# A change to a kernel

A Trainium2 kernel in raw Bass. Each change is traced through the code before it is run; then its result is given, and at the end why.

## The inputs

From the reference program:

~~~python
D_MODEL = 1024
BATCH = 1
SEQ = 512
DEPTH = 2
CHUNK = 64
N_A_LAYERS = DEPTH // 2
N_B_LAYERS = DEPTH - N_A_LAYERS
SSM_EXPAND = 2
D_INNER = SSM_EXPAND * D_MODEL
SSM_HEAD_DIM = 64
SSM_HEADS = D_INNER // SSM_HEAD_DIM
SSM_GROUPS = 8
SSM_HEADS_PER_GROUP = SSM_HEADS // SSM_GROUPS
D_STATE = 128
D_CONV = 4
CONV_DIM = D_INNER + 2 * SSM_GROUPS * D_STATE
D_IN_PROJ = 2 * D_INNER + 2 * SSM_GROUPS * D_STATE + SSM_HEADS
DT_MIN = 1e-3
DT_MAX = 1e-1
SB_HEADS = 16
SB_HEAD_DIM = D_MODEL // SB_HEADS
SB_WIDTH = SB_HEADS * SB_HEAD_DIM
Q_BLOCK = 128
D_FF = 4 * D_MODEL
DEEPNORM_ALPHA = (2 * DEPTH) ** 0.25
DEEPNORM_BETA = (8 * DEPTH) ** -0.25
LN_EPS = 1e-5
RMS_EPS = 1e-5
DEPTH_2 = 1
HEAD_DIM = 64
RWKV_HEADS = 8
RWKV_WIDTH = RWKV_HEADS * HEAD_DIM
ATT_HEADS = 8
ATT_WIDTH = ATT_HEADS * HEAD_DIM
IDX_HEADS = 8
IDX_DIM = 64
DECAY_RANK = 64
AAA_RANK = 64
GATE_RANK = 128
MAX_TOPK = 256
ROPE_THETA = 10000.0
D_FF_2 = ((8 * D_MODEL // 3 + 255) // 256) * 256
def setup_inputs(seed=0):
    out = dict(first_inputs(seed))
    for name, value in second_inputs(seed + 1).items():
        if name != "x":
            out[name + "_2"] = value
    return out
def setup_inputs(seed=0):
    import zlib
    import numpy as np
    out = dict(_drawn_inputs(seed))
    spreads = {}
    factors = {'ssm_conv_b': 2.854, 'k_k_2': 46.237, 'k_a_2': 2.833, 'lnx_g_2': 3.516, 'lnx_b_2': 24.234}
    for name, (base, spread) in spreads.items():
        noise = np.random.default_rng([zlib.crc32(name.encode()), seed]).standard_normal(out[name].shape)
        drawn = base * np.exp(spread * noise) if base else spread * noise
        out[name] = __import__('jax').numpy.asarray(drawn.astype(out[name].dtype))
    for name, factor in factors.items():
        out[name] = (out[name] * factor).astype(out[name].dtype)
    return out
~~~

## The kernel

This version passes the check below. Parts that the changes do not touch are left out, as marked.

~~~python
import itertools
import math
from contextlib import ExitStack
from dataclasses import dataclass
import numpy as np
import concourse.bass as bass
from concourse import mybir
F32 = mybir.dt.float32
F32R = mybir.dt.float32r
ALU = mybir.AluOpType
ACT = mybir.ActivationFunctionType
AX_X = mybir.AxisListType.X
P = 128
SEQ = 512
NT = SEQ // P
D = 1024
KD = D // P
WIDE = 512
# ... lines 19 to 24 left out
BANKS = 8
# ... lines 26 to 41 left out
RW = 512
# ... lines 43 to 48 left out
NHP = NHEAD // 2
DECAY_UNIT = math.exp(-0.5)
# ... lines 51 to 63 left out
class Gemm:
# ... lines 65 to 82 left out
        self.count = kit.tiles - self.tile0
# ... lines 84 to 86 left out
    def tensor(self, pe, x, after=None, norm=None):
# ... lines 88 to 104 left out
    def part(self, pe, x, i, tile, n, blocks, from_block=0):
# ... lines 106 to 109 left out
        for b, m in order:
# ... lines 111 to 118 left out
            for k in range(nk):
                xk = x(k0 + k)
                pairs = ((w.high, xk.high), (w.low, xk.high), (w.high, xk.low))
                for q, (wp, xp) in enumerate(pairs):
                    first = b == 0 and k == 0 and q == 0
# ... lines 124 to 172 left out
    def halves(self, pe, x, n, blocks, norm):
        kit = self.kit
        half = SEQ // 2
        for s in range(2):
            norm.wait_read(pe, 2 * s + 1)
            cols = slice(s * half, (s + 1) * half)
            for b, (k0, nk) in enumerate(blocks):
# ... lines 180 to 183 left out
                for m in range(n // P):
# ... lines 185 to 188 left out
                    for k in range(nk):
                        xk = x(k0 + k)
                        for q, (wp, xp) in enumerate(((w.high, xk.high), (w.low, xk.high), (w.high, xk.low))):
                            first = b == 0 and k == 0 and q == 0
# ... lines 193 to 204 left out
    def wait_tile(self, eng, n):
        eng.wait_ge(self.kit.tile_ready, self.tile0 + n + 1)
        return self.kit.psum[:, self.bank(n), :]
    def wait_free(self, eng, n):
        eng.wait_ge(self.kit.tile_free, self.tile0 + n + 1)
class Project:
    def __init__(self, kit, w, k_tiles, k_from=0, by_column=None, tail=TAIL, after=None, attend=None):
        self.kit, self.by_column, self.after, self.attend = kit, by_column, after, attend
# ... lines 213 to 217 left out
        self.count = 2 * NT
# ... lines 219 to 255 left out
    def tensor(self, pe, x, before=None, norm=None):
        kit = self.kit
        i = self.chunk0
        core = self.by_column
# ... lines 260 to 304 left out
    def wait_tile(self, eng, i):
        eng.wait_ge(self.kit.tile_ready, self.tile0 + i + 1)
        return self.kit.psum[:, self.bank(i), :]
    def wait_free(self, eng, i):
        eng.wait_ge(self.kit.tile_free, self.tile0 + i + 1)
class Chain:
    def __init__(self, eng, sem):
        self.eng, self.sem, self.n = eng, sem, 0
    def __call__(self, ins):
        self.n += 1
        ins.then_inc(self.sem, 1)
        self.eng.wait_ge(self.sem, self.n)
    def mark(self, ins):
        self.n += 1
        ins.then_inc(self.sem, 1)
# ... lines 320 to 322 left out
class Kit:
    def __init__(self, nc, ctx):
        self.nc, self.ctx = nc, ctx
        self.chunks, self.chunk_over, self.tiles, self.parts_used = [], [], 0, 0
        self.psum = self.tensor_psum("psum", [P, BANKS, WIDE])
# ... lines 328 to 337 left out
        self.tile_ready = self.sem("tile_ready")
        self.tile_free = self.sem("tile_free")
# ... lines 340 to 346 left out
    def tensor_sb(self, name, shape, dtype=F32):
        return self.ctx.enter_context(self.nc.sbuf_tensor(name, shape, dtype))
    def split_chunks(self, pool, upto):
        for i in range(self.split_done, min(upto, len(self.chunks))):
# ... lines 351 to 357 left out
            for k in range(nk):
                low = pool.tensor_tensor(part.low[:, k, 0:n], raw[:, k, :], part.high[:, k, 0:n].bitcast(F32), ALU.subtract)
# ... lines 360 to 363 left out
    def tensor_psum(self, name, shape):
        return self.ctx.enter_context(self.nc.psum_tensor(name, shape, F32))
# ... lines 366 to 369 left out
    def sem(self, name):
        return self.ctx.enter_context(self.nc.semaphore(name))
# ... lines 372 to 375 left out
def add_tiles(dve, m, gemm, scale):
# ... lines 377 to 382 left out
    gemm.wait_free(dve, gemm.count - 1)
class Norm:
# ... lines 385 to 390 left out
        self.both = mode == "ln+rms"
# ... lines 392 to 400 left out
    def turn(self, pe, t):
        pe.wait_ge(self.s_norm, self.tok0 + t + 1)
        for j in range(2):
            bank = self.gemm.bank(2 * t + j)
            for q in range(4):
                mm = pe.transpose(self.kit.psum[:, bank, q * P:(q + 1) * P],
                                  self.unit[:, t, (4 * j + q) * P:(4 * j + q + 1) * P], self.m.ident[:, :])
            mm.then_inc(self.s_tr, 1)
# ... lines 409 to 412 left out
    def low_parts(self, dve, t):
        m = self.m
        for j in range(2):
# ... lines 416 to 420 left out
            else:
                for q in range(4):
                    ins = dve.scalar_tensor_tensor(out=low[:, q], in0=ps[:, q], scalar=m.col(self.gain, 4 * j + q),
                                                   in1=high[:, q].bitcast(F32), op0=ALU.mult, op1=ALU.subtract)
                ins.then_inc(self.s_tf, 1)
# ... lines 426 to 451 left out
    def vector(self, dve):
        m = self.m
        step = self.kit.vector_chain(dve)
        for t in range(NT):
# ... lines 456 to 459 left out
            if self.mode in ("ln", "ln+rms"):
# ... lines 461 to 463 left out
                ins = dve.scalar_tensor_tensor(out=ht, in0=ht, scalar=r, in1=m.rows[:, 1, :], op0=ALU.mult, op1=ALU.add)
# ... lines 465 to 474 left out
            elif self.mode == "rms":
                r = self.inverse(dve, step, t, 0)
                ins = dve.tensor_scalar(m.unit[:, t, :], ht, r, None, ALU.mult)
            else:
                r = self.inverse(dve, step, t, 0)
                if t == NT - 1:
                    ins = dve.scalar_tensor_tensor(out=ht[:, 0:WIDE], in0=ht[:, 0:WIDE], scalar=r, in1=m.rows[:, 0, 0:WIDE],
                                                   op0=ALU.mult, op1=ALU.mult)
                    ins.then_inc(self.s_norm, 1)
                    ins = dve.scalar_tensor_tensor(out=ht[:, WIDE:D], in0=ht[:, WIDE:D], scalar=r, in1=m.rows[:, 0, WIDE:D],
                                                   op0=ALU.mult, op1=ALU.mult)
                else:
                    ins = dve.scalar_tensor_tensor(out=ht, in0=ht, scalar=r, in1=m.rows[:, 0, :], op0=ALU.mult, op1=ALU.mult)
            if self.both:
                continue
            ins.then_inc(self.s_norm, 1)
# ... lines 491 to 494 left out
    def scalar(self, act):
        m = self.m
        def root(t):
# ... lines 498 to 500 left out
            if self.both:
# ... lines 502 to 510 left out
                act.activation(m.unit[:, t, :], m.h[:, t, :], ACT.Copy, scale=m.rstd[:, t:t + 1]).then_inc(self.s_norm, 1)
        def high(t):
            if self.final is not None:
                return
            for j in range(2):
# ... lines 516 to 518 left out
                if not self.rms:
                    ins = act.activation(dst, ps, ACT.Copy)
                else:
                    for q in range(4):
                        ins = act.activation(dst[:, q], ps[:, q], ACT.Copy, scale=m.col(self.gain, 4 * j + q))
                ins.then_inc(self.s_high, 1)
# ... lines 525 to 533 left out
    def rows(self, act, gain, bias=None):
        act.dma_start(self.m.rows[:, 0, :], gain.partition_broadcast(P)).then_inc(self.s_rows, 16)
        if bias is not None:
            act.dma_start(self.m.rows[:, 1, :], bias.partition_broadcast(P)).then_inc(self.s_rows, 16)
# ... lines 538 to 578 left out
def mlp(nc, kit, m, w1, w2, tag, mode="ln", eps="ln", gain=None):
# ... lines 580 to 582 left out
    before = kit.norm
# ... lines 584 to 595 left out
    def scalar(act):
        norm.rows(act, *m.ln_rows[tag])
        for n in range(2 * HALF):
# ... lines 599 to 605 left out
            if n == HALF:
                act.wait_ge(kit.tile_ready, down[0].tile0 + down[0].count)
# ... lines 608 to 627 left out
def load_parameters(m, a, sp):
    at = 0
    for name, n in ROWS:
        sp.dma_start(m.par_rows[at:at + n, 0, :], a[name].rearrange("(r c) -> r c", c=P)).then_inc(m.parameter_rows_landed, 16)
# ... lines 632 to 660 left out
def mamba_in(nc, kit, m, a):
# ... lines 662 to 684 left out
    PARAMETERS, TURNED_DT, SUMS = 2 * NT + 1, 2 * NT + 2, 2 * NT + 3
# ... lines 686 to 709 left out
    def last_start(pe, t):
        if t == 1:
            pe.wait_ge(s_tf, TURNED)
        else:
            g1.wait_free(pe, g1.count - NT + (-2, None, 0, 2)[t])
# ... lines 715 to 720 left out
    def tensor(pe):
# ... lines 722 to 755 left out
        def turn(n):
            pe.wait_ge(s_silu, n + 1)
            if n < 2:
                pe.wait_ge(s_dt, SPLIT_SUMS)
            else:
                pe.wait_ge(s_tf, n - 1)
            for c in range(NT):
                mm = pe.transpose(kit.psum[:, BK + n % 2, c * P:(c + 1) * P], tile(n)[:, c * P:(c + 1) * P],
                                  m.ident[:, :])
            mm.then_inc(s_tr, 1)
# ... lines 766 to 788 left out
        first = g0.stream(pe, m.x_tile, 1)
# ... lines 790 to 793 left out
        for j in range(len(g1.parts)):
            at = [11, 12, 14, 15] if j == 0 else [4, 7, 10, 13]
# ... lines 796 to 859 left out
    def scalar(act):
# ... lines 861 to 865 left out
        def time_steps():
            act.wait_ge(s_par, LANDED)
            act.activation(m.head_rows[:, 1, :], m.head_rows[:, 1, :], ACT.Exp).then_inc(s_exp, 1)
# ... lines 869 to 871 left out
            act.activation(m.dt_abs[:, :, :], m.dt_abs[:, :, :], ACT.Exp, scale=-1.0).then_inc(s_exp, 1)
            act.wait_ge(s_exp, 2)
            act.activation(m.dt_abs[:, :, :], m.dt_abs[:, :, :], ACT.Ln, bias=m.one).then_inc(s_exp, 1)
            act.wait_ge(s_xt, SUMS)
            cs, end = kit.psum[:, 7, 0:P], kit.psum[:, 7, P:2 * P]
            act.activation(m.cs_cols[:, :, :].rearrange("p a b -> p (a b)"), cs, ACT.Copy)
            act.activation(m.ecs[:, :, :].rearrange("p a b -> p (a b)"), cs, ACT.Exp)
            act.activation(m.eend[:, :, :].rearrange("p a b -> p (a b)"), end, ACT.Exp).then_inc(s_exp, 1)
            act.activation(m.sums_r, kit.psum[0:2 * SSM_HEADS, 6, :], ACT.Copy).then_inc(s_exp, 1)
            act.wait_ge(s_dt, TO_END)
            act.activation(m.wend[:, :, :], m.wend[:, :, :], ACT.Exp).then_inc(s_exp, 1)
# ... lines 883 to 915 left out
class StateSpaceCore:
    PART = 2 * NT
    STEPS = NT * SSM_GROUPS
    GW = HPG * 64
    SUMS, DECAYS, OUTPUTS, TURNS = 1, 3, 5, 7
    AHEAD, LONGER = 6, (1, 3, 4, 8, 12, 15, 19, 22, 26, 29)
    CONVOLVED = {1: 1, 3: 2, 4: 3}
    LAST_SILU = 6
    def __init__(self, nc, kit, m, a):
# ... lines 925 to 930 left out
        for j in range(SSM_GROUPS // 2):
            at = [i for i in range(self.STEPS) if self.AHEAD + sum(self.pieces[:i + 1]) >= 4 * NT * (j + 2)]
# ... lines 933 to 963 left out
    def turn(self, pe, k):
        kit, m = self.kit, self.m
        pe.wait_ge(self.s_norm, 2 * NT * (k // NT + 1))
        if k >= 1:
            pe.wait_ge(self.s_yl, k)
        for c in range(NT):
            mm = pe.transpose(kit.psum[:, self.TURNS, c * P:(c + 1) * P], m.y[:, c, k * P:(k + 1) * P], m.ident[:, :])
        mm.then_inc(self.s_tr, 1)
    def start(self, pe, t, n):
        if n == 0:
            self.g.wait_free(pe, self.g.count - NT + t)
# ... lines 975 to 985 left out
    def between(self, pe, n, b, t):
        left = [k for i in range(self.STEPS, self.STEPS + 2 * NT) for k in self.turns(i)]
        at = 2 * b + t // 2 if n == 0 and t % 2 == 1 else None
        late = [0] + list(range(5, 9))
        assert len(left) == len(late)
        if at in late:
# ... lines 992 to 1053 left out
    def scalar(self, act):
        kit, m = self.kit, self.m
        def exp(i):
            c, g = self.split(i)
            act.wait_ge(self.s_dec, i + 1)
            for r in range(HPG):
                h = g * HPG + r
                fall = kit.psum[:, self.DECAYS, r * P:(r + 1) * P]
                ins = act.activation(fall, fall, ACT.Relu, bias=m.cs_cols[:, c, h:h + 1], scale=-1.0)
            ins.then_inc(self.s_fall, 1)
# ... lines 1064 to 1083 left out
        def inverse(j):
            r = m.gstd[:, :, 2 * j:2 * j + 2]
            act.wait_ge(self.s_ss, 2 * NT * (j + 1))
            act.activation(r, m.gss[:, :, 2 * j:2 * j + 2], ACT.Ln, bias=m.eps["rms"], scale=1.0 / self.GW).then_inc(self.s_rms, 1)
            act.wait_ge(self.s_rms, 2 * j + 1)
            act.activation(r, r, ACT.Exp, scale=-0.5).then_inc(self.s_rms, 1)
        def normalise(j):
            act.wait_ge(self.s_rms, 2 * j + 2)
            for t in range(NT):
                for g in (2 * j, 2 * j + 1):
                    act.activation(self.x(t, g), self.x(t, g), ACT.Copy, scale=m.gstd[:, t, g:g + 1]).then_inc(self.s_norm, 1)
# ... lines 1095 to 1120 left out
    def gpsimd(self, pool):
        kit, m = self.kit, self.m
        def weigh(i):
# ... lines 1124 to 1127 left out
            ins = pool.tensor_tensor(self.by_head(m.xdt[:, i % 2, :]), x, over(m.dt[:, c, self.heads(g)], 64), ALU.mult)
            if c < NT - 1:
                ins = pool.tensor_tensor(self.by_head(m.xw[:, i % 2, :]), x, over(m.wend[:, c, self.heads(g)], 64), ALU.mult)
            ins.then_inc(self.s_xw, 1)
# ... lines 1132 to 1144 left out
    def vector(self, dve):
# ... lines 1146 to 1152 left out
        def fold(i):
            c, g = self.split(i)
            y, s = self.x(c, g), m.state[:, g % 2, :]
            yb, new = kit.psum[:, self.OUTPUTS, :], kit.psum[:, self.SUMS, P:P + self.GW]
            dve.wait_ge(self.s_y, i + 1)
            if c == 0:
                dve.tensor_copy(s, new).then_inc(self.s_new, 1)
            elif c < NT - 1:
                dve.wait_ge(self.s_new, self.states(i - 1))
                st(dve.tensor_tensor(self.by_head(s), self.by_head(s), over(m.eend[:, c, self.heads(g)], 64), ALU.mult))
                dve.tensor_tensor(s, s, new, ALU.add).then_inc(self.s_new, 1)
# ... lines 1164 to 1195 left out
def mamba_core(nc, kit, m, a):
    m.core = StateSpaceCore(nc, kit, m, a)
    return m.core.tensor, m.core.vector, m.core.scalar, m.core.gpsimd
def sb_project(nc, kit, m, a):
    gq = Gemm(kit, a["sb_w_q"], KD, 0, D, True)
    gk = Gemm(kit, a["sb_w_k"], KD, 0, D, True)
    gv = Gemm(kit, a["sb_w_v"], KD, 0, D, False)
    before, m.sb_values = kit.norm, gv
# ... lines 1204 to 1213 left out
    def shift(act, n, pieces=range(3)):
        b, at = n % NT, cols(n)
        gv.wait_free(act, n)
        for piece in pieces:
            lo, hi, to = ((0, 112, 1), (112, P - 1, 113), (P - 1, P, 0))[piece]
            if piece < 2 or b < NT - 1:
                act.dma_start(m.vStep[to:to + hi - lo, b + piece // 2, at], m.vTok[lo:hi, b, at]).then_inc(s_vs[n // NT], 16)
    def tensor(pe):
# ... lines 1222 to 1228 left out
        for u in range(3):
            go_on(NT)
            gv.wait_free(pe, NT - 1)
            m.attend.logits(pe, u)
        go_on(NT)
    def scalar(act):
# ... lines 1235 to 1240 left out
        for n in range(gv.count):
# ... lines 1242 to 1244 left out
            ps = gv.wait_tile(act, n)
# ... lines 1246 to 1260 left out
def sb_attend(nc, kit, m, a):
# ... lines 1262 to 1277 left out
    def block(b):
        return slice(b * P, (b + 1) * P)
# ... lines 1280 to 1294 left out
    def tensor(pe):
        def turn(u):
            pe.wait_ge(s_w, u + 1)
            if u >= 1:
                pe.wait_ge(s_c, u)
            else:
                m.sb_values.wait_free(pe, 2 * NT - 1)
            for s in range(2):
                for b in range(UNITS[u][1] + 1):
                    mm = pe.transpose(kit.psum[:, TURNED + s, block(b)], keep(u)[:, s, block(b)], m.ident[:, :])
            mm.then_inc(s_t, 1)
# ... lines 1306 to 1325 left out
    def sigmoids(act, u):
        act.wait_ge(s_z, 2 * u + 2)
        act.activation(keep(u), logit_banks(u), ACT.Sigmoid, scale=-1.0).then_inc(s_k, 1)
# ... lines 1329 to 1346 left out
    def vector(dve):
        def survive(u):
            dve.wait_ge(s_k, u + 1)
            n = width(u)
            for s in range(2):
                x = keep(u)[:, s][:, ::-1]
                ins = dve.tensor_tensor_scan(x, x, m.future[:, SEQ - n:][:, ::-1], 1.0, ALU.mult, ALU.max)
            ins.then_inc(s_w, 1)
# ... lines 1355 to 1365 left out
    def bank_free(pe, bank):
        at = (bank - base) % BANKS
        if at < NT:
            pe.wait_ge(s_k, U)
        elif at < NT + 2:
            pe.wait_ge(s_c, U)
        else:
            pe.wait_ge(s_of, PAIRS - 1 + (at - NT - 2))
# ... lines 1374 to 1388 left out
def second_front(nc, kit, m, a):
# ... lines 1390 to 1396 left out
    gv = Gemm(kit, w_in, KD, 8 * P, RW, True, banks=NT, by_tile=True)
    before = kit.norm
    WIDE_ROWS = [12, 13, 4, 5, 6, 7, 0, 1, 2, 3, 8, 9, 10, 11]
    STEPS = NT * NHEAD
# ... lines 1401 to 1417 left out
    s_sh = kit.sem("shift_own_part_ready")
# ... lines 1419 to 1429 left out
    s_lin = kit.sem("lora_inputs_ready")
    s_lo = kit.sem("preparation_products_ready")
    s_act = kit.sem("preparation_products_read")
    s_kk = kit.sem("key_squares_ready")
    s_ki = kit.sem("key_norm_inverse_ready")
# ... lines 1435 to 1440 stand in the diff
        return slice(s * 64, (s + 1) * 64)
    def score(t):
        at = t * (t + 1) // 2 * P
        return m.score[:, at:at + (t + 1) * P]
    def bias(t):
        at = t * (t + 1) // 2 * P
        return m.bias_r[:, at:at + (t + 1) * P]
# ... lines 1448 to 1455 left out
    def tensor(pe):
        qkv = ga.stream(pe, m.x_tile)
        wide = itertools.chain(*(g.stream(pe, m.x_tile) for g in (gl, gk, gr, gv)))
# ... lines 1459 to 1461 left out
        def turn_narrow():
            gj.wait_free(pe, 0)
            for t in range(NT):
                mm = pe.transpose(kit.psum[:, 5, t * NARROW:(t + 1) * NARROW], m.kidx[0:NARROW, block(t)],
# ... lines 1466 to 1483 left out
        def index_pair(p):
# ... lines 1485 to 1489 left out
            for s in range(2):
                pe.matmul(kit.psum[:, 4 + (2 * p + s) % 4, 0:n], m.idxF[half(s), hp, block(t)], m.kidx[half(s), 0:n],
# ... lines 1492 to 1505 left out
        def logits(p):
# ... lines 1507 to 1511 left out
            for s in range(2):
                pe.matmul(kit.psum[:, 4 + s, 0:n], m.attq[half(s), hp, block(t)], m.attk[half(s), hp, 0:n],
# ... lines 1514 to 1516 left out
            for s in range(2):
                pe.matmul(kit.psum[:, 4 + s, 0:n], m.ident_r[:, :], bias(t), start=False, stop=True).then_inc(s_lg, 1)
        def turn(i):
            t = pair(i // 2)[0]
            pe.wait_ge(s_sc, i + 1)
            if i >= 1:
                pe.wait_ge(s_tc, i)
            for b in range(t + 1):
                mm = pe.transpose(kit.psum[:, 6, block(b)], m.prob[:, i % 4, block(b)], m.ident[:, :])
            mm.then_inc(s_pt, 1)
        def out(p):
# ... lines 1528 to 1531 left out
            for b in range(t + 1):
                for s in range(2):
                    mm = pe.matmul(kit.psum[half(s), 7, 0:P], m.vT[:, b, (2 * hp + s) * 64:(2 * hp + s + 1) * 64],
                                   m.probT[:, s, block(b)], start=(b == 0), stop=(b == t), skip_group_check=True)
# ... lines 1536 to 1588 left out
    def scalar(act):
# ... lines 1590 to 1596 left out
        def copy_index(t):
            act.wait_ge(s_tr, 2 * t + 2)
            ps = kit.psum[:, 4 + (2 * t) % 4, :]
            act.activation(m.idxF[:, :, block(t)], ps.rearrange("p (q c) -> p q c", q=4), ACT.Copy).then_inc(s_tf, 1)
# ... lines 1601 to 1603 left out
            act.activation(m.kidx[64:P, block(t)], ps[64:P, P:2 * P], ACT.Copy).then_inc(s_tf, 1)
# ... lines 1605 to 1610 left out
        def copy_qk(t):
            for j in range(2):
# ... lines 1613 to 1615 left out
                if j == 0:
                    act.activation(m.attq[:, :, block(t)], ps, ACT.Copy, scale=HD ** -0.5).then_inc(s_qf, 1)
                else:
                    act.activation(m.attk[:, :, block(t)], ps, ACT.Copy).then_inc(s_qf, 1)
        def own_part(n):
            f = WIDE_ROWS[n]
            act.wait_ge(kit.tile_ready, gl.tile0 + n + 1)
            ps = kit.psum[:, (gl.tile0 - gl.phase0 + n) % NT, :]
            act.activation(m.rwF[:, f, :], ps, ACT.Copy, scale=m.rest_mu[:, f:f + 1]).then_inc(s_sh, 1)
        def exp(i):
# ... lines 1626 to 1629 left out
            act.activation(m.prob[:, i % 4, 0:n], kit.psum[:, 4 + i % 2, 0:n], ACT.Exp, bias=m.nmax[:, i % 4, :],
# ... lines 1631 to 1639 left out
        def normalise(p):
            n = pair(p)[2]
            act.wait_ge(s_inv, p + 1)
            for s in range(2):
                x = m.prob[:, (2 * p + s) % 4, 0:n]
                act.activation(x, x, ACT.Copy, scale=m.prec[:, s, :]).then_inc(s_sc, 1)
        def sparse_out(p):
            t, hp, n = pair(p)
            act.wait_ge(s_o, p + 1)
            act.activation(m.ybF[:, hp, block(t)], kit.psum[:, 7, 0:P], ACT.Copy).then_inc(s_yc, 1)
        for n in range(gi.count):
# ... lines 1651 to 1673 left out
        own_part(0)
        own_part(1)
        for p in range(PAIRS + 2):
# ... lines 1677 to 1687 left out
            for n in landed(p):
                own_part(n)
        act.wait_ge(kit.tile_free, gl.tile0 + 2)
        act.activation(m.rwF[0:64, 12, :], m.rwF[0:64, 12, :], ACT.Tanh).then_inc(s_lin, 1)
        act.activation(m.rwF[:, 13, :], m.rwF[:, 13, :], ACT.Sigmoid).then_inc(s_lin, 1)
        own_part(10)
        for t in range(NHP):
            act.wait_ge(s_lo, 2 * t + 1)
            act.activation(m.sg[:, t, :], kit.psum[:, 4 + (2 * t) % 4, :], ACT.Sigmoid, bias=m.col("w0", t)).then_inc(s_act, 1)
            act.wait_ge(s_lo, 2 * t + 2)
            act.activation(m.aF[:, t, :], kit.psum[:, 4 + (2 * t + 1) % 4, :], ACT.Sigmoid, bias=m.col("a0", t))\
               .then_inc(s_act, 1)
# ... lines 1700 to 1716 stand in the diff
            pool.wait_ge(s_acc, (t + 1) * NHEAD)
            last = score(t)[:, t * P:]
            pool.affine_select(out=last, in_=last, compare_op=ALU.is_ge, fill=FUTURE,
                               base=0, pattern=[[-1, P]], channel_multiplier=1).then_inc(s_fut, 1)
        cut_pair_masks(kit, m, pool)
        kit.split_chunks(pool, gv.last_chunk)
    def vector(dve):
# ... lines 1724 to 1746 left out
        def choose(t, rounds=ROUNDS, first=True, last=True):
            sc, wk = score(t), m.work[:, 0:(t + 1) * P]
            if first:
# ... lines 1750 to 1752 left out
            else:
                if first:
# ... lines 1755 to 1762 left out
            dve.tensor_scalar(bias(t), sc, -FAR, FAR, ALU.mult, ALU.add).then_inc(s_bias, 1)
        def shift(n):
            f = WIDE_ROWS[n]
            dve.wait_ge(s_sh, n + 1)
            p, ps = m.rwF[:, f, :], kit.psum[:, (gl.tile0 - gl.phase0 + n) % NT, :]
# ... lines 1768 to 1774 left out
        def inverse(p):
            dve.wait_ge(s_p, 2 * p + 2)
            rows = slice((2 * p) % 4, (2 * p) % 4 + 2)
# ... lines 1778 to 1787 left out
        for i in range(STEPS):
# ... lines 1789 to 1791 left out
            elif i >= 2 * NHEAD:
# ... lines 1793 to 1801 left out
        for p in range(PAIRS + 2):
# ... lines 1803 to 1807 left out
            elif p < 12:
# ... lines 1809 to 1814 left out
        for t in range(NHP):
            k, kk = m.rwF[:, 4 + t, :], m.kkF[:, t, :]
            step(dve.tensor_scalar(kk, k, m.col("k_k", t), None, ALU.mult))
            dve.tensor_tensor(m.sqF[:, t, :], kk, kk, ALU.mult).then_inc(s_kk, 1)
        def decay_sums(t):
            k, ae = m.rwF[:, 4 + t, :], m.tmpF[:, 0, :]
            dve.wait_ge(s_act, 2 * t + 2)
            step(dve.tensor_scalar(ae, m.aF[:, t, :], -1.0, m.col("k_a", t), ALU.add, ALU.mult))
            dve.scalar_tensor_tensor(out=k, in0=ae, scalar=1.0, in1=k, op0=ALU.add, op1=ALU.mult)
            cs, sg = m.cs[t], m.sg[:, t, :]
            for c in range(NT):
                step.mark(dve.tensor_tensor_scan(cs[:, block(c)], m.ones[:, :], sg[:, block(c)], 0.0, ALU.mult, ALU.add))
            step.wait()
            ends = cs.rearrange("p (c l) -> p c l", l=P)[:, :, P - 1]
            dve.tensor_scalar(m.mid[:, 0, t, :], ends, DECAY_UNIT / 2, None, ALU.mult)
            dve.tensor_scalar(m.mid[:, 1, t, :], ends, -DECAY_UNIT / 2, None, ALU.mult)
            dve.tensor_tensor(sg, cs, sg, ALU.subtract).then_inc(s_ds, 1)
# ... lines 1832 to 1834 left out
        dve.wait_ge(s_act, 2 * NHP + 1)
        step(dve.tensor_scalar(m.by_head[:, :], m.by_head[:, :], 1e-12, None, ALU.max))
        dve.reciprocal(m.by_head[:, :], m.by_head[:, :]).then_inc(s_ki, 1)
        decay_sums(NHP - 1)
        def key_norm(t):
# ... lines 1840 to 1860 stand in the diff
    s_tr = kit.sem("chunk_turn_read")
    s_ne = kit.sem("near_products_ready")
    s_kb = kit.sem("near_products_copied")
    s_fc = kit.sem("far_products_copied")
    s_pr = kit.sem("pair_products_ready")
# ... lines 1866 to 1884 left out
    def rows(g):
        return slice(g * 64, g * 64 + 64)
# ... lines 1887 to 1890 left out
    def level_part(c, at):
        a0 = level_banks(c)[0]
        return kit.psum[:, a0:a0 + 2, at:at + 256].rearrange("p g (q c) -> p g q c", q=NHP)
    def cell(c, at, u, h):
        a0, col = level_banks(c)[0] + u // NHP, at + (u % NHP) * 64
        return kit.psum[rows(h), a0, col:col + 64]
    def side(u, h):
        return h if u < NHP else 1 - h
    ORDER = [(u + NHP * far, h) for u in range(NHP) for far in range(2) for h in range(2)]
    def level_banks(c):
        return 2 * (c % 2), 2 * (c % 2) + 1
    def near_half(c, n):
        a0 = level_banks(c)[0]
        return kit.psum[:, a0:a0 + 2, 256 * n:256 * n + 256].rearrange("p g (q c) -> p g q c", q=NHP)
    def far_half(g):
        return kit.psum[64:P, 4 + 3 * g, 0:256].rearrange("p (q c) -> p q c", q=NHP)
    def groups(ap):
        return ap.rearrange("p (g q) c -> p g q c", g=2)
    def cut_near(n):
# ... lines 1910 to 1917 left out
    def block(c, h=None):
        if h is None:
            return slice(c * P, (c + 1) * P)
        return slice(c * P + h * 64, c * P + h * 64 + 64)
    def head(h):
        return slice(h * 64, (h + 1) * 64)
    kap = lambda g, q, blk: m.kkF[rows(g), q, blk]
    rho = lambda g, q, blk: m.rwF[rows(g), q, blk]
    bet = lambda g, q, blk: m.aF[rows(g), q, blk]
# ... lines 1927 to 1947 stand in the diff
                        for g in range(2):
                            mm = pe.matmul(near_half(c, n)[rows(h), g, q], left(g, q, block(c, h)),
                                           right(g, q, block(c, h)), start=True, stop=True)
            mm.then_inc(s_ne, 1)
        def far(c):
            pe.wait_ge(s_tr, 4 * c + 4)
            for q in range(NHP):
                for g in range(2):
                    mm = pe.matmul(far_half(g)[:, q], kap(g, q, block(c, 1)), bet(g, q, block(c, 0)),
                                   start=True, stop=True)
            mm.then_inc(s_ne, 1)
        def pairs(c, n):
            if n == 0:
                pe.wait_ge(s_tr, 4 * c + 3)
            elif n == 1:
# ... lines 1963 to 1966 left out
            for q in range(NHP):
                for g in range(2):
                    mm = pe.matmul(quad(PAIR_BANKS[n][g])[:, q], left(g, q, block(c)), right(g, q, block(c)),
# ... lines 1970 to 1987 left out
        def level_x(c, lv):
# ... lines 1989 to 1991 left out
            for u, h in ORDER:
                if lv < LAST or h == 0:
                    at = rows(side(u, h))
                    mm = pe.matmul(cell(c, 256, u, h), m.Yc[s][at, u, :], m.U[s][at, u, :], start=True, stop=True)
# ... lines 1996 to 2052 left out
        def outputs(c):
# ... lines 2054 to 2062 left out
            for q in range(NHP if c > 0 else 0):
                for g in range(2):
                    mm = pe.matmul(quad(7)[rows(g), q], m.S[d][rows(g), q, :], rho(g, q, block(c)), start=False,
                                   stop=True, skip_group_check=True)
            mm.then_inc(s_y, 1)
        for k in range(NT + 1):
# ... lines 2069 to 2075 stand in the diff
                level_x(k - 1, 4)
            if new:
                far(k)
                pairs(k, 0)
            if old:
                level_y(k - 1, 4)
            if new:
# ... lines 2083 to 2085 left out
            if new:
# ... lines 2087 to 2090 left out
            if new:
# ... lines 2092 to 2094 left out
            if new:
# ... lines 2096 to 2099 left out
            if new:
# ... lines 2101 to 2103 left out
            if new:
# ... lines 2105 to 2108 left out
            if new:
# ... lines 2110 to 2112 left out
            if new:
# ... lines 2114 to 2116 left out
            if new:
# ... lines 2118 to 2120 left out
    def scalar(act):
        def copies(c):
# ... lines 2123 to 2125 left out
            for n, dst in enumerate((m.kapC, m.betC, m.gamC, m.vC)):
                act.wait_ge(s_tt, 4 * c + n + 1)
                act.activation(dst[d][:, :], kit.psum[:, 4 + n, :], ACT.Copy).then_inc(s_tr, 1)
        def far(c):
            act.wait_ge(s_ne, 2 * c + 2)
            for g in range(2):
                ins = act.activation(groups(m.farL[c % 2][rows(1)])[:, g], far_half(g), ACT.Copy)
            ins.then_inc(s_fc, 1)
# ... lines 2134 to 2141 left out
        def diagonal(c):
# ... lines 2143 to 2147 left out
            for h in range(2):
                ins = act.activation(full[rows(h), :, rows(h)], m.Xc[s][rows(h)], ACT.Copy)
            ins.then_inc(s_xf, 1)
# ... lines 2151 to 2155 left out
        def corrections(c):
            act.wait_ge(s_z, 3 * c + 3)
            sa = m.SA[:, :].rearrange("p (q g d) -> p q g d", g=2, d=64)
            for g in range(2):
                ins = act.activation(sa[:, :, g, :], kit.psum[:, 5 + g, 0:NHP * 64].rearrange("p (q d) -> p q d", d=64),
                                     ACT.Copy, scale=-1.0)
            ins.then_inc(s_sa, 1)
        def outputs(c):
            act.wait_ge(s_y, c + 1)
            act.activation(m.yaF[:, :, block(c)], quad(7), ACT.Copy).then_inc(s_yc, 1)
        for k in range(NT + 1):
            new, old = k < NT, k >= 1
            if old:
                level_u(k - 1, 4)
            if new:
# ... lines 2171 to 2174 left out
            if new:
# ... lines 2176 to 2178 left out
            if new:
# ... lines 2180 to 2182 left out
            if new:
# ... lines 2184 to 2186 left out
            if new:
# ... lines 2188 to 2190 left out
            if new:
# ... lines 2192 to 2194 left out
            if new:
# ... lines 2196 to 2198 left out
            if new:
# ... lines 2200 to 2202 left out
    def gpsimd(pool):
        def level(c, lv):
            s = c % 2
            if lv == 1:
                pool.wait_ge(s_kb, c + 1)
            else:
                pool.wait_ge(s_u[s], product(c, lv - 1))
# ... lines 2210 to 2215 stand in the diff
            new, old = k < NT, k >= 1
            if old:
                level(k - 1, 4)
            if new:
                level(k, 1)
            if old:
                level(k - 1, 5)
            if new:
                level(k, 2)
            if new:
                level(k, 3)
    def vector(dve):
        step = kit.vector_chain(dve)
        def near(c):
            s = c % 2
            dve.wait_ge(s_ne, 2 * c + 1)
            if c >= 2:
                dve.wait_ge(s_lm[s], mask(c, 0))
            dve.tensor_copy(groups(m.kb[s]), near_half(c, 0)).then_inc(s_kb, 1)
        def near_x(c):
            s = c % 2
# ... lines 2237 to 2242 stand in the diff
            d = c % 2
            dve.wait_ge(s_pr, 3 * c + n + 1)
            if c >= 2 and n == 0:
                dve.wait_ge(s_y, c - 1)
# ... lines 2247 to 2261 left out
        def new_state(c):
            dve.wait_ge(s_n, c + 1)
            old, s = m.S[c % 2][:, :, :], m.S[(c + 1) % 2][:, :, :]
            new = kit.psum[:, 6, 0:NHP * 64].rearrange("p (q d) -> p q d", d=64)
            if c > 0:
                ins = dve.tensor_tensor(s, old, new, ALU.add)
            else:
                ins = dve.tensor_copy(s, new)
            ins.then_inc(s_st, 1)
            dve.wait_ge(s_st, 2 * c + 1)
            step(dve.tensor_tensor(s, s, over(m.emid[:, c, :], 64), ALU.mult))
            dve.tensor_tensor(s, s, over(m.emid[:, c + 1, :], 64), ALU.mult).then_inc(s_st, 1)
# ... lines 2274 to 2284 stand in the diff
                level_x(k - 1, 5)
# ... lines 2286 to 2291 stand in the diff
                level_x(k, 2)
                level_x(k, 3)
            if 1 <= k < NT:
                new_state(k - 1)
    return tensor, vector, scalar, gpsimd
def finish_merge(nc, kit, m, a):
# ... lines 2298 to 2325 left out
    SUMS, BONUS, SQUARES, GATE, SPREAD = (NHP * n for n in range(5))
    def bank(n):
        return kit.psum[:, 5 + n % 3, :]
    def tensor(pe):
# ... lines 2330 to 2355 left out
        for t in range(NHP):
# ... lines 2357 to 2360 left out
            pe.matmul(bank(8 + t), m.g_up[:, t * P:(t + 1) * P], m.rwF[:, 13, :], start=True, stop=True).then_inc(s_fp, 1)
# ... lines 2362 to 2372 left out
        for j, (ga, gb, ya, yb) in enumerate(plan):
# ... lines 2374 to 2382 left out
    def scalar(act):
# ... lines 2384 to 2400 left out
        for t in range(NHP):
            act.wait_ge(s_bv, t + 1)
            act.activation(m.bonus[:, t, :], m.bonus[:, t, :], ACT.Identity, bias=m.col("lnx_b", t)).then_inc(s_bb, 1)
# ... lines 2404 to 2417 left out
    def vector(dve):
# ... lines 2419 to 2423 left out
        for t in range(NHP):
# ... lines 2425 to 2427 left out
            dve.scalar_tensor_tensor(out=m.bonus[:, t, :], in0=m.rwF[:, t, :], scalar=m.col("r_k", t),
                                     in1=m.rwF[:, 4 + t, :], op0=ALU.mult, op1=ALU.mult).then_inc(s_bo, 1)
        for t in range(NHP):
            dve.wait_ge(s_fp, BONUS + t + 1)
            dve.tensor_tensor(m.bonus[:, t, :], m.rwF[:, 8 + t, :], bank(4 + t), ALU.mult).then_inc(s_bv, 1)
# ... lines 2433 to 2469 left out
def ffn(nc, kit, m, a, final):
# ... lines 2471 to 2480 left out
    before = kit.norm
# ... lines 2482 to 2493 left out
    def scalar(act):
        norm.rows(act, m.normf)
        n = 0
        for q, sub in enumerate(plan):
            for gg, gu in sub:
# ... lines 2499 to 2504 left out
                for i in range(gu.count):
                    act.wait_ge(s_mul, n + i + 1)
                    if q == 1 and n + i == HALF[1]:
                        act.wait_ge(kit.tile_ready, down[0].tile0 + down[0].count)
# ... lines 2509 to 2537 left out
class Memory:
    def __init__(self, kit):
# ... lines 2540 to 2572 left out
        self.mid = kit.tensor_sb("half_chunk_decay", [P, 2, NHP, NT])
        self.emid = kit.tensor_sb("exp_half_chunk_decay", [P, NT, NHP])
        hid = kit.nc.alloc_sbuf_tensor_at("hidden_split", [P, 2, HID, SEQ], F32R, offset=big_at)
        self.hid = Split(hid[:, 0], hid[:, 1])
        self.col0, at = {}, 0
# ... lines 2578 to 2623 left out
        self.rwF = self.part(b, 0, RW_COLS // P, SEQ)
# ... lines 2625 to 2637 left out
        self.kkF, self.aF, self.sg = (self.part(b, 7168 + 2048 * n, NHP, SEQ) for n in range(3))
        self.yaF = self.kkF
        self.sqF = self.part(b, 15360, NHP, SEQ)
        self.tmpF = self.part(b, 17408, 1, SEQ)
        self.eF = [[self.part(mem, at, SEQ) for mem, at in homes] for homes in (
            ((b, 17920), (b, 18432), (b, 18944)), ((r, 512), (r, 1024), (r, 1536)),
            ((b, 15360), (b, 15872), (b, 16384)), ((b, 16896), (r, 0), (b, 6144)))]
        self.cs = [self.part(mem, at, SEQ) for mem, at in ((s, 0), (s, 512), (b, 19456), (b, 19968))]
        self.up_w = self.part(r, 0, RW)
        near = 2 * NHP
        self.kb = [self.part(b, 11264 + WIDE * n, near, 64) for n in range(2)]
        self.farL = [self.part(b, 12288 + WIDE * n, near, 64) for n in range(2)]
        self.Xc, self.Yc, self.U, self.level = (
            [self.part(b, 15360 + 1024 * k + WIDE * n, near, 64) for n in range(2)] for k in range(4))
# ... lines 2652 to 2657 left out
        self.S = [self.part(b, 6144, NHP, 64), self.part(b, 6400, NHP, 64)]
# ... lines 2659 to 2677 left out
    def part(self, mem, at, *dims):
        ap = mem[:, at:at + int(np.prod(dims))]
# ... lines 2680 to 2682 left out
        return ap.rearrange(f"p ({' '.join(names)}) -> p {' '.join(names)}", **dict(zip(names, dims)))
    def col(self, name, k):
        return self.par_cols[:, 0, self.col0[name] + k:self.col0[name] + k + 1]
def build(nc, a, out):
    with ExitStack() as ctx:
# ... lines 2688 to 2695 left out
        m.ln_rows = {"mix1": (a["ln_mix_g"][0, :], a["ln_mix_b"][0, :]), "mlp1": (a["ln_mlp_g"][0, :], a["ln_mlp_b"][0, :]),
                     "mix2": (a["ln_mix_g"][1, :], a["ln_mix_b"][1, :]), "mlp2": (a["ln_mlp_g"][1, :], a["ln_mlp_b"][1, :])}
        plan = [
            ("mamba_in", lambda: mamba_in(nc, kit, m, a)),
            ("mamba_core", lambda: mamba_core(nc, kit, m, a)),
            ("mix1", lambda: project_norm(nc, kit, m, a["w_out"], X_TILES, m.y_tile, ALPHA, "mix1", late=True)),
            ("mlp1", lambda: mlp(nc, kit, m, a["mlp_w1"][0], a["mlp_w2"][0], "mlp1")),
            ("sb_project", lambda: sb_project(nc, kit, m, a)),
            ("sb_attend", lambda: sb_attend(nc, kit, m, a)),
            ("mix2", lambda: project_norm(nc, kit, m, a["sb_w_o"], KD, m.x_tile, ALPHA, "mix2", attend=m.attend)),
            ("mlp2", lambda: mlp(nc, kit, m, a["mlp_w1"][1], a["mlp_w2"][1], "mlp2", mode="ln+rms", eps="norm",
                                 gain="norm1_g")),
            ("second_front", lambda: second_front(nc, kit, m, a)),
            ("rwkv_scan", lambda: rwkv_scan(nc, kit, m, a)),
            ("finish_merge", lambda: finish_merge(nc, kit, m, a)),
            ("norm2", lambda: project_norm(nc, kit, m, a["w_out_2"], KD, m.merged_tile, 1.0, "norm2", gain="norm2_g",
# ... lines 2712 to 2718 stand in the diff
                kit.phase_tile0 = kit.tiles
            phases.append(make())
            meet = name not in flowing
            meets.append(meet)
        out_written = kit.sem("out_written")
        block = ctx.enter_context(nc.Block())
        def run(eng, which):
            met = 0
            for phase, meet in zip(phases, meets):
# ... lines 2728 to 2733 left out
        @block.sync
        def _(sp):
            x = a["x"].rearrange("b (t p) d -> (b p) t d", p=P)
            def chunk(i):
                w, k, nk, c, n = kit.chunks[i]
                if i >= RING:
                    sp.wait_ge(kit.chunk_split, i - RING + 1)
                src = w[k * P:(k + nk) * P, c:c + n].rearrange("(k p) n -> p k n", p=P)
                sp.dma_start(kit.ring[i % RING][:, 0:nk, 0:n], src).then_inc(kit.chunk_landed[i % RING], 16)
# ... lines 2743 to 2746 left out
            for i in range(1, len(kit.chunks)):
# ... lines 2748 to 2754 left out
            for n in range(2):
                half = slice(n * WIDE, (n + 1) * WIDE)
# ... lines 2757 to 2759 left out
        @block.tensor
        def _(pe):
            run(pe, 0)
        @block.vector
        def _(dve):
            run(dve, 1)
        @block.scalar
        def _(act):
            run(act, 2)
        @block.gpsimd
# ... lines 2770 to 2803 left out
~~~

## The check

Each version is built for the chip and then run in the instruction-level simulator with its race detector on. The run must end, and the outputs must be finite and agree with the reference within bounds. A version can fail by a data race, a semaphore race, a deadlock, NaN or inf, wrong values, a read of memory that it has not written, or a refusal by the build. The simulator fills memory that was never written with NaN and refuses most reads of bytes that still belong to an earlier tile.

## Change 1, to the kernel above

~~~diff
--- before.py
+++ after.py
@@ -1435,6 +1435,9 @@
     s_ds = kit.sem("decay_scan_ready")
     s_ex = kit.sem("decay_factors_ready")
     s_use = kit.sem("decay_factors_used")
+    DECAYS = [(0, range(NT)), (1, range(NT)), (2, range(1)), (3, range(1)), (2, range(1, NT)), (3, range(1, NT))]
+    OWN_PARTS = {(3, 0): 12, (2, 1): 13}
+    FIRST_READY, REST_READY = (1, 2, 3, 4), (1, 2, 5, 6)
     def block(t):
         return slice(t * P, (t + 1) * P)
     def half(s):
@@ -1700,17 +1703,19 @@
         own_part(11)
         act.wait_ge(s_lo, 3 * NHP)
         act.activation(m.by_head[:, :], kit.psum[:, 4, 0:m.by_head.shape[1]], ACT.Sqrt).then_inc(s_act, 1)
-        for t in range(NHP):
+        for t, chunks in DECAYS:
             act.wait_ge(s_ds, t + 1)
             e, cs, prev = m.eF[t], m.cs[t], m.sg[:, t, :]
-            for c in range(NT):
+            for c in chunks:
                 mid, nmid = m.mid[:, 0, t, c:c + 1], m.mid[:, 1, t, c:c + 1]
                 act.activation(e[0][:, block(c)], prev[:, block(c)], ACT.Exp, bias=mid, scale=-DECAY_UNIT)
                 act.activation(e[1][:, block(c)], cs[:, block(c)], ACT.Exp, bias=mid, scale=-DECAY_UNIT)
-                act.activation(e[2][:, block(c)], cs[:, block(c)], ACT.Exp, bias=nmid, scale=DECAY_UNIT)
-            act.activation(m.emid[:, :, t], m.mid[:, 1, t, :], ACT.Exp).then_inc(s_ex, 1)
-            if t >= 2:
-                own_part(10 + t)
+                ins = act.activation(e[2][:, block(c)], cs[:, block(c)], ACT.Exp, bias=nmid, scale=DECAY_UNIT)
+            if chunks[-1] == NT - 1:
+                ins = act.activation(m.emid[:, :, t], m.mid[:, 1, t, :], ACT.Exp)
+            ins.then_inc(s_ex, 1)
+            if (t, chunks[0]) in OWN_PARTS:
+                own_part(OWN_PARTS[t, chunks[0]])
     def gpsimd(pool):
         for t in range(NT):
             kit.split_chunks(pool, ga.chunk0 + 10 + t)
@@ -1840,21 +1845,22 @@
             dve.wait_ge(s_lo, 3 * NHP + t + 1)
             step(dve.tensor_tensor(m.kkF[:, t, :], m.kkF[:, t, :], kit.psum[:, 4 + (t + 1) % 4, :], ALU.mult))
             step(dve.tensor_tensor(m.aF[:, t, :], m.aF[:, t, :], m.kkF[:, t, :], ALU.mult))
-        def factors(t):
-            dve.wait_ge(s_ex, t + 1)
-            for x, f in zip((m.rwF[:, t, :], m.rwF[:, 4 + t, :], m.kkF[:, t, :], m.aF[:, t, :]), (1, 2, 0, 2)):
-                dve.tensor_tensor(x, x, m.eF[t][f], ALU.mult).then_inc(s_use, 1)
         key_norm(0)
         key_norm(1)
         shift(11)
         key_norm(2)
-        factors(0)
         key_norm(3)
-        factors(1)
-        factors(2)
+        for t in range(NHP):
+            factors(dve, t, True)
         shift(12)
-        factors(3)
+        factors(dve, 0, False)
         shift(13)
+    def factors(dve, t, first):
+        dve.wait_ge(s_ex, (FIRST_READY if first else REST_READY)[t])
+        at = slice(0, P) if first else slice(P, SEQ)
+        for x, f in zip((m.rwF[:, t, at], m.rwF[:, 4 + t, at], m.kkF[:, t, at], m.aF[:, t, at]), (1, 2, 0, 2)):
+            dve.tensor_tensor(x, x, m.eF[t][f][:, at], ALU.mult).then_inc(s_use, 1)
+    m.front_last, m.factors, m.factors_used = gv, factors, s_use
     return tensor, vector, scalar, gpsimd
 def rwkv_scan(nc, kit, m, a):
     s_tt = kit.sem("chunk_turned")
@@ -1927,21 +1933,26 @@
     gam = lambda g, q, blk: m.rwF[rows(g), 4 + q, blk]
     PAIRS = [(gam, kap), (bet, rho), (gam, rho)]
     def tensor(pe):
-        def turn(c):
+        def turn(c, sources=range(4)):
+            pe.wait_ge(m.factors_used, 4 * NHP if c == 0 else 8 * NHP)
             if c >= 1:
                 pe.wait_ge(s_pm, 6 * c)
             if c >= 2:
                 pe.wait_ge(s_sa, 3 * (c - 1))
                 pe.wait_ge(s_st, 2 * (c - 1) - 1)
                 pe.wait_ge(s_yc, c - 1)
-            for n, src in enumerate((m.kkF, m.aF, m.rwF, m.rwF)):
-                off = (0, 0, 4, 8)[n]
+            for n in sources:
+                src, off = (m.kkF, m.aF, m.rwF, m.rwF)[n], (0, 0, 4, 8)[n]
+                if c == 0 and n == 3:
+                    m.front_last.wait_free(pe, m.front_last.count - 1)
                 for q in range(NHP):
                     mm = pe.transpose(kit.psum[:, 4 + n, q * P:(q + 1) * P], src[:, off + q, block(c)], m.ident[:, :])
                 mm.then_inc(s_tt, 1)
         def near(c):
             if c >= 2:
                 pe.wait_ge(s_xo, c - 1)
+            if c == 0:
+                m.front_last.wait_free(pe, m.front_last.count - 2)
             for n, left, right in ((0, kap, bet), (1, bet, kap)):
                 for q in range(NHP):
                     for h in range(2):
@@ -2069,7 +2080,11 @@
             new, old = k < NT, k >= 1
             if old:
                 level_u(k - 1, 4)
-            if new:
+            if k == 0:
+                turn(k, range(3))
+                near(k)
+                turn(k, (3,))
+            elif new:
                 turn(k)
                 near(k)
             if old:
@@ -2210,6 +2225,7 @@
             pool.tensor_tensor(m.level[s], m.kb[s], across(m.pair_mask[:, 1 + lv, 0:64], HEADS), ALU.mult)\
                 .then_inc(s_lm[s], 1)
         cut = Chain(pool, s_z0)
+        m.front_last.wait_tile(pool, m.front_last.count - 1)
         for s in range(2):
             cut(pool.memset(m.X[s].rearrange("p g q c -> p (g q) c")[rows(1), :, rows(0)], 0.0))
         for k in range(NT + 1):
@@ -2237,6 +2253,8 @@
             x = groups(m.Xc[s])
             if c >= 2:
                 dve.wait_ge(s_xf, c - 1)
+            if c == 0:
+                dve.wait_ge(m.factors_used, 6 * NHP)
             step(dve.tensor_tensor(x, near_half(c, 1), cut_near(0), ALU.mult))
             dve.tensor_tensor(x, cut_near(7), x, ALU.subtract).then_inc(s_xu[s], 1)
         def pairs(c, n):
@@ -2274,11 +2292,15 @@
         for k in range(NT + 1):
             new, old = k < NT, k >= 1
             if new:
+                if k == 0:
+                    m.factors(dve, 2, False)
                 near(k)
             if old:
                 level_x(k - 1, 4)
             if new:
                 near_x(k)
+                if k == 0:
+                    m.factors(dve, 1, False)
                 pairs(k, 0)
                 pairs(k, 1)
             if old:
@@ -2286,6 +2308,8 @@
             if new:
                 level_x(k, 1)
                 pairs(k, 2)
+                if k == 0:
+                    m.factors(dve, 3, False)
             if old:
                 level_x(k - 1, 6)
             if new:
@@ -2712,7 +2736,7 @@
                                            mode="rms", eps="norm", merged=True)),
             ("last", lambda: ffn(nc, kit, m, a, out)),
         ]
-        flowing = ("mamba_in", "mamba_core", "mix1", "mlp1", "sb_project", "sb_attend", "mix2", "mlp2", "finish_merge", "norm2")
+        flowing = ("mamba_in", "mamba_core", "mix1", "mlp1", "sb_project", "sb_attend", "mix2", "mlp2", "second_front", "finish_merge", "norm2")
         phases, meets, meet = [], [], True
         for name, make in plan:
             if meet:
~~~

### Trace

1. Diff inventory.
- `second_front`: adds the tables `DECAYS`, `OWN_PARTS`, `FIRST_READY` and `REST_READY`. The ACT decay loop now makes six passes over `m.eF`, `m.sg`, `m.cs`, `m.mid` and `m.emid`, with one `s_ex` increment each, and moves `own_part(12)` and `own_part(13)`.
- `factors` becomes a two-part function (columns 0:128 and 128:512). It increments `s_use` 4 times per call, and is exported with `gv` and `s_use`.
- PE `turn` gains waits on `factors_used`, a `sources` argument and a wait for the last tile before source 3. `near(0)` waits for tile count-2. The k=0 order becomes turn 0..2, near, turn 3.
- Pool waits for the last tile before the `m.X` memset.
- DVE `near_x(0)` waits for 24. Three late `factors` calls are placed in k=0.
- `second_front` joins `flowing`, which removes the meeting before `rwkv_scan`.

2. ACT counts. Passes by index are (0,all), (1,all), (2,chunk 0), (3,chunk 0), (2,1..3), (3,1..3), so `s_ex` reaches 1..6. First columns of t=0..3 are ready at 1,2,3,4, which is `FIRST_READY`. The rest are ready at 1,2,5,6, which is `REST_READY`. `ins` is always bound. `emid` for t is written where `chunks[-1] == 3`, in passes 0, 1, 4 and 5, before that pass's increment. The queue is strict FIFO, so the last instruction's increment covers the earlier ones. The table and the waits agree.

3. `own_part` order. Part 12 follows pass 3 and part 13 follows pass 4, so `s_sh` still rises 13 then 14. DVE does `shift(12)`, `factors(dve, 0, False)`, `shift(13)`. `factors(dve, 3, True)` needs `s_ex` 4, which precedes `own_part(12)`, and nothing in ACT's decay loop waits on `s_use` or on DVE after `s_ds`. No cycle arises there.

4. Column coverage. Each t gets one True and one False call: True for 0..3 and False for 0 in the front, then False for 2, 1, 3 in the scan. The total is 8 calls × 4 = 32 = 8*NHP. The first 16 are all True calls. At `near_x(0)` the count is 16 + 4 (t=0) + 4 (t=2) = 24 = 6*NHP. All increments come from DVE in order, so no other increment can satisfy a wait.

5. PE operands in k=0. `turn(0)` reads `block(0)` of `kkF`, `aF`, `rwF[4..7]` and `rwF[8..11]`; `near(0)` reads `kap` and `bet` in block 0; `pairs(0)` reads `rho` and `gam` in block 0. All multiplied columns come from the True calls, covered by the wait for 16. Rows 8..11 are the last four of `WIDE_ROWS`; rows 10 and 11 are n=12 and 13. Only source 3 reads them, after `wait_free(pe, count - 1)`. For c=1, `turn` waits for 32 before reading columns 128 and up. Operands close.

6. Does a PSUM bank collide? `near(0)` writes banks 0 and 1. Tile n of the wide group sits at `(gl.tile0 - gl.phase0 + n) % NT`, and n=13 may still be read by ACT `own_part(13)` and DVE `shift(13)`. The tile counts of `ga`, `gj` and `gi` are left out. Taking 12 for q, k, v by token, 1 narrow and 4 for index queries, the offset is 17 up to a multiple of 4: n=13 is bank 30 % 4 = 2, n=12 is bank 1 and n=11 is bank 0. Waiting for n=12 frees 0 and 1, which fits `count - 2`. The offset itself is inferred. Banks 2 and 3 are first used by chunk 1, after the full wait.

7. Banks 4..7. `key_norm(t)` reads 5, 6, 7, 4 through stepped DVE instructions ahead of the True calls. ACT's `Sqrt` reads bank 4 ahead of the decay passes, and `FIRST_READY[3]` puts it before count 16. `turn(0)` follows all of them.

8. Aliases with the late factors, in columns of `b`. `eF[2]` is 15360, 15872, 16384, which are `Xc[0]`, `Xc[1]`, `Yc[0]`. `near_x(0)` writes `Xc[0]`: `factors(2, False)` has waited for `s_ex` 5 and stands before it on DVE, and the wait for 24 confirms completion. The writer of `Yc[0]` is left out. `eF[3]` has 16896 (`Yc[1]`, chunk 1) and 6144 (both `S`). `new_state(0)` writes `S[1]` at k=1, after `factors(3, False)`. Closed for the printed writers.

9. `eF[0]` is 17920, 18432, 18944, being `U[1]`, `level[0]`, `level[1]`. Pool writes `level[0]` after `s_kb` 1, which `near(0)` raises after DVE has run `factors(0, False)`. `sg` covers `kb` and `farL`: `kb[0]` is `sg[0]` at 11264, read last by ACT in pass 0, before `s_ex` 1. `farL[0]` is `sg[2]`, written by ACT's `far(0)` after its wait for `s_ne` 2, which PE raises only after waiting for `s_tr` 4 from ACT's `copies(0)`, issued after the passes. Ordered.

10. Could DVE `pairs(0, ·)` overwrite `cs[3]` or another operand that ACT still reads in pass 5? PE `pairs(0, 0)` waits for `s_tr` 3, and `s_tr` is raised by ACT `copies(0)`, which follows ACT's whole front. DVE then waits for `s_pr`. Ordered whatever the destination.

11. Could ACT `copies(0)` overwrite `eF[1]` in `r`, which `factors(1, False)` reads late? The homes of `kapC`, `betC`, `gamC` and `vC` are left out. Printed homes show no overlap. This remains the open risk, with the home of `m.X`, whose memset waits for the last tile's matmuls.

12. Pair masks. `cut_pair_masks` on Pool was ordered before DVE `near_x(0)` by the removed meeting. Pool now runs it before `split_chunks(pool, gv.last_chunk)`. The gv tiles need chunks through that split, provided they were not already split; PE near waits for gv tiles, and DVE near waits for `s_ne`. The chain Pool, PE, ACT/DVE, PE, DVE orders the masks before the read. The exact chunk a tile needs is left out, but a complete contraction needs the final k rows.

13. Deadlock at k=0. DVE `factors(2, False)` and `factors(3, False)` need only ACT's front. PE `turn(0, (3,))` needs `shift(13)`, which precedes DVE's scan. PE `turn(1)` needs 32, reached after DVE `pairs(0, 2)`, whose products PE issues in k=0. ACT `copies(0)` waits only on turns. `emid` is read by `new_state(0)` after the wait for `s_ex` 6. No cycle.

14. WAW and RAW on columns. `outputs(0)` writes `yaF` = `kkF` block 0, disjoint from late factors on 128:512. `rwF[4+t]` from `decay_sums` is ordered to the factors through `s_ds`, ACT and `s_ex`. Phase tile numbering: the scan prints no `Gemm`, and `finish_merge` still begins after a meeting, so bank numbering stays.

15. Weighing. No printed line gives a fault. The riskiest new access is the write of banks 0 and 1 by `near(0)` beside reads of the last front tile, closed by `m.front_last.wait_free(pe, m.front_last.count - 2)` with n=13 in bank 2. Next is the `Xc[0]` overwrite of `eF[2][0]`, closed by the wait for `6 * NHP`. What remains is a possible race through an unprinted home. The forecast is a pass.

Verdict before the run: it passes the check (chance of passing: 79 in 100).

### Result

The version passed the check.

## Why change 1 passed

A near version failed with a data race:

~~~text
PsumBankConflict: PSUM bank conflict (core 0): Activation READ(psum) and the earlier PE WRITE(psum) both use PSUM bank 2, partitions 0-31, and nothing orders them: the earlier instruction is PE instruction #7803 and engine Activation is only synchronized with PE instructions through #7790.
Prior Instruction I-9783 :  PE Matmult wait:S[tile_free]>=214 out=[dt.float32@psum_set+1024:[[4096, 64], [1, 64]]] in=[dt.float32@big_set+9216:[[20768, 64], [1, 64]], dt.float32@big_set+7168:[[20768, 64], [1, 64]]] start_tensor_calc=True stop_tensor_calc=True tile_size=(64, 64) tile_position=(0, 0) 
[cut]
~~~

From that version to this one:

~~~diff
--- before.py
+++ after.py
@@ -1905,5 +1905,5 @@
     ORDER = [(u + NHP * far, h) for u in range(NHP) for far in range(2) for h in range(2)]
     def level_banks(c):
-        return 2 - 2 * (c % 2), 3 - 2 * (c % 2)
+        return 2 * (c % 2), 2 * (c % 2) + 1
     def near_half(c, n):
         a0 = level_banks(c)[0]
@@ -1953,5 +1953,5 @@
                 pe.wait_ge(s_xo, c - 1)
             if c == 0:
-                m.front_last.wait_free(pe, m.front_last.count - 3)
+                m.front_last.wait_free(pe, m.front_last.count - 2)
             for n, left, right in ((0, kap, bet), (1, bet, kap)):
                 for q in range(NHP):
~~~

The easiest place to break was the start of `near(0)`, which now writes PSUM while the last front tiles may still be read. For c=0 `level_banks` gives banks 0 and 1. `m.front_last.wait_free(pe, m.front_last.count - 2)` waits for tile n=12 of the 14 wide tiles, leaving only n=13, the last.

The near version differs in exactly these two places. Its `level_banks(0)` gave banks 2 and 3, and it waited for `count - 3`. The message shows that wait as `S[tile_free]>=214`, so tile0 + count is 216 and tiles n=12 and n=13 were still open. The write starts at element 1024, and 1024 / 512 is bank 2. Its operands at 9216 and 7168 are `aF` and `kkF`, so it is a matmul of `near(0)`. The Activation read is likely `own_part(13)`; the message does not name its line.

With n=13 in bank 2, n=12 lies in bank 1. The passing version therefore waits for 215 before writing banks 0 and 1. It first touches bank 2 in chunk 1, behind the full wait in `turn(0, (3,))`. The rule is from the message, and the Trainium skill's PSUM page agrees: two engines on one bank and quadrant need an ordering, whatever the addresses.

On a chip. No chip run of this version is shown, and a pass in the simulator leaves that open.

The trace in hindsight. The forecast was right. Step 6 decided it: n=13 in bank 2, n=12 in bank 1, `near(0)` in banks 0 and 1. Step 6's offset of 17, up to a multiple of 4, rested on assumed tile counts; the near run's bank 2 is consistent with the bank it gives. Recounted: `6 * NHP` = 16 + 4 + 4 = 24, `factors_used` ends at 32, and the overlaps of `eF[2]` with `Xc` and `Yc[0]` match their offsets.

Step 11 (unprinted homes), step 12 (the chunk a tile needs) and part of step 13 (left-out PE lines) rested on code that is not printed. The pass settles for the simulator that no race or deadlock arises there.

To carry over. When a meeting between phases is removed, map each last tile of the old phase to its PSUM bank, and check that the new phase's first writes wait for every tile still open in the banks they take. A change of bank assignment and the tile count waited for must be checked together.
